# A change to a kernel

A Trainium2 kernel in Tile. Each change is traced through the code before it is run; then its result is given, and at the end why.

## The inputs

From the reference program:

~~~python
D_MODEL = 1024
BATCH = 1
SEQ = 512
DEPTH = 1
MOBA_HEADS = 8
MOBA_HEAD_DIM = 64
MOBA_BLOCK = 256
MOBA_TOPK = 3
MOBA_Q_CHUNK = 16
RET_HEADS = 8
RET_QK_DIM = 64
RET_V_DIM = 128
RET_CHUNK = 128
D_FF = 4 * D_MODEL
ROPE_THETA = 10000.0
EPS = 1e-6
MOBA_W = MOBA_HEADS * MOBA_HEAD_DIM
RET_QK_W = RET_HEADS * RET_QK_DIM
RET_V_W = RET_HEADS * RET_V_DIM
IN_SPLITS = (MOBA_W, MOBA_W, MOBA_W, RET_QK_W, RET_QK_W, RET_V_W, RET_V_W, D_MODEL, D_MODEL)
IN_WIDTH = 3 * MOBA_W + 2 * RET_QK_W + 2 * RET_V_W + 2 * D_MODEL
N_ADA = 6
kernel_name = "hybrid_moba_retention_adaln_block"
_drawn_inputs = setup_inputs
def setup_inputs(seed: int = 0) -> dict:
    key = jax.random.key(seed)
    ks = jax.random.split(key, 16)
    f32 = jnp.float32
    def nrm(k, shape, fan_in):
        return jax.random.normal(k, shape, f32) * (fan_in ** -0.5)
    return {
        "x": jax.random.normal(ks[0], (BATCH, SEQ, D_MODEL), f32),
        "c": jax.random.normal(ks[1], (BATCH, D_MODEL), f32),
        "ln1_w": 1.0 + 0.02 * jax.random.normal(ks[2], (DEPTH, D_MODEL), f32),
        "ln2_w": 1.0 + 0.02 * jax.random.normal(ks[3], (DEPTH, D_MODEL), f32),
        "w_ada": nrm(ks[4], (DEPTH, D_MODEL, N_ADA * D_MODEL), D_MODEL),
        "b_ada": 0.02 * jax.random.normal(ks[5], (DEPTH, N_ADA * D_MODEL), f32),
        "w_in": nrm(ks[6], (DEPTH, D_MODEL, IN_WIDTH), D_MODEL),
        "ret_gn_w": 1.0 + 0.02 * jax.random.normal(ks[7], (DEPTH, RET_V_W), f32),
        "w_moba_o": nrm(ks[8], (DEPTH, MOBA_W, D_MODEL), MOBA_W),
        "w_ret_o": nrm(ks[9], (DEPTH, RET_V_W, D_MODEL), RET_V_W),
        "w_out": nrm(ks[10], (DEPTH, D_MODEL, D_MODEL), D_MODEL),
        "w_ff1": nrm(ks[11], (DEPTH, D_MODEL, D_FF), D_MODEL),
        "w_ff2": nrm(ks[12], (DEPTH, D_FF, D_MODEL), D_FF),
        "final_norm_w": 1.0 + 0.02 * jax.random.normal(ks[13], (D_MODEL,), f32),
    }
def setup_inputs(seed=0):
    import zlib
    import numpy as np
    out = dict(_drawn_inputs(seed))
    spreads = {}
    factors = {'ln1_w': 5.173, 'ln2_w': 13.841, 'ret_gn_w': 21.781, 'final_norm_w': 7.516}
    for name, (base, spread) in spreads.items():
        noise = np.random.default_rng([zlib.crc32(name.encode()), seed]).standard_normal(out[name].shape)
        drawn = base * np.exp(spread * noise) if base else spread * noise
        out[name] = __import__('jax').numpy.asarray(drawn.astype(out[name].dtype))
    for name, factor in factors.items():
        out[name] = (out[name] * factor).astype(out[name].dtype)
    return out
~~~

## The kernel

This version passes the check below. Parts that the changes do not touch are left out, as marked.

~~~python
from collections import deque
from contextlib import ExitStack, nullcontext
import concourse.bass as bass
import concourse.tile as tile
from concourse import bass_utils, mybir
from concourse._compat import with_exitstack
F32 = mybir.dt.float32
F32R = mybir.dt.float32r
AF = mybir.ActivationFunctionType
ALU = mybir.AluOpType
AX = mybir.AxisListType
P = 128
D = 1024
S = 512
NT = S // P
NK = D // P
DFF = 4096
HD = 64
EPS = 1e-6
MQ, MK, MV, RQ, RK, RV, RG, GA, GR = 0, 512, 1024, 1536, 2048, 2560, 3584, 4608, 5632
@with_exitstack
def block_kernel(
# ... lines 23 to 29 left out
    b_ada: bass.AP,
    w_in: bass.AP,
    ret_gn_w: bass.AP,
    w_moba_o: bass.AP,
    w_ret_o: bass.AP,
    w_out: bass.AP,
    w_ff1: bass.AP,
    w_ff2: bass.AP,
    final_norm_w: bass.AP,
    k_rope: bass.AP,
    k_decay: bass.AP,
    k_cap: bass.AP,
    k_ident: bass.AP,
    out: bass.AP,
):
    nc = tc.nc
    w_ada, w_in, w_moba_o, w_ret_o, w_out, w_ff1, w_ff2 = (
        w[0] for w in (w_ada, w_in, w_moba_o, w_ret_o, w_out, w_ff1, w_ff2)
    )
    xs, outs = x[0], out[0]
    ACT, DVE, POOL, PE = nc.scalar, nc.vector, nc.gpsimd, nc.tensor
    dma = nc.sync.dma_start
    def pool(name, side="left"):
        stack = ExitStack()
        p = stack.enter_context(tc.tile_pool(name=name, bufs=1, side=side, reuse_waits="tile"))
        return stack, p
    psum = ctx.enter_context(tc.tile_pool(name="psum", bufs=1, space=bass.MemoryType.PSUM))
    def ps(tag):
        return psum.tile([P, 512], F32, name=f"ps_{tag}", tag=tag, bufs={"acc": 4, "S": 2, "PT": 1, "O": 1}[tag])
    g_stack, G = pool("G")
    ctx.enter_context(g_stack)
    h_stack, H = pool("H")
    hh = [H.tile([P, S], F32R, name=f"hh{j}", tag=f"hh{j}") for j in range(NK)]
    hl = [H.tile([P, S], F32R, name=f"hl{j}", tag=f"hl{j}") for j in range(NK)]
    z_stack, Z = pool("Z", "right")
    vm_stack, VM = pool("VM", "right")
    st_stack, ST = pool("start")
    ident = G.tile([P, P], F32, name="ident")
    dma(ident, k_ident)
    crow = ST.tile([8, P], F32, name="crow")
    dma(crow, c[0].rearrange("(a b) -> a b", b=P))
    params = ST.tile([72, P], F32, name="params")
    cap = G.tile([P, P], F32, name="cap")
    def load_params():
        for row, src in ((0, ln1_w), (8, ln2_w), (16, ret_gn_w), (24, b_ada)):
            n = src.shape[1] // P
            dma(params[row : row + n, :], src[0].rearrange("(a b) -> a b", b=P))
        dma(cap, k_cap)
    ones = G.tile([P, P], F32R, name="ones")
    ones32 = ST.tile([P, P], F32, name="ones32")
    POOL.memset(ones32, 1.0)
    DVE.tensor_copy(ones, ones32)
    mhalf = G.tile([P, 1], F32, name="mhalf")
    POOL.memset(mhalf, -0.5)
    epsc = G.tile([P, 1], F32, name="epsc")
    POOL.memset(epsc, EPS)
    c_ps = ps("O")
    PE.transpose(c_ps[:, :8], crow, ident[:8, :8])
    ccol = ST.tile([P, 8], F32, name="ccol")
    DVE.tensor_copy(ccol, c_ps[:, :8])
    csig = ST.tile([P, 8], F32, name="csig")
    ACT.activation(csig, ccol, AF.Sigmoid)
    cact = G.tile([P, 8], F32, name="cact")
    DVE.tensor_mul(cact, ccol, csig)
    cols = G.tile([P, 72], F32, name="cols")
    cols1 = G.tile([P, 72], F32, name="cols1")
    def param_columns():
        cols_ps = ps("O")
        PE.transpose(cols_ps[:, :72], params, ident[:72, :72])
        DVE.tensor_copy(cols, cols_ps[:, :72])
        DVE.tensor_scalar_add(cols1, cols, 1.0)
    def ln1c(j):
        return cols[:, j : j + 1]
    def ln2c(j):
        return cols[:, 8 + j : 9 + j]
    def gnc(j):
        return cols[:, 16 + j : 17 + j]
    def badac(i, j, plus1=False):
        return (cols1 if plus1 else cols)[:, 24 + 8 * i + j : 25 + 8 * i + j]
    pieces = [0]
    def load_raw(parts, width=1024):
        raw = G.tile([P, 1024], F32, name="raw", tag="raw", bufs=3)
        for view, src in parts:
            dma(view(raw), src)
        return raw
    def load_w(parts, width=1024, lo_engine=None, pool=G):
        raw = load_raw(parts)
        hi = pool.tile([P, 1024], F32R, name="whi", tag="whi", bufs=4 if pool is G else 2)
        lo = pool.tile([P, 1024], F32R, name="wlo", tag="wlo", bufs=4 if pool is G else 2)
        ACT.activation(hi[:, :width], raw[:, :width], AF.Copy)
        pieces[0] += 1
        eng = lo_engine or POOL
        eng.tensor_sub(lo[:, :width], raw[:, :width], hi[:, :width].bitcast(F32))
        return hi, lo
    def v3(t, n):
        return t.rearrange("p (k n) -> p k n", n=n)
    def rows(w, k0, nk, c0, n):
        return w[k0 * P : (k0 + nk) * P, c0 : c0 + n].rearrange("(k p) n -> p k n", p=P)
    def load_256(w, k0, c0):
        hi, lo = load_w([(lambda t: v3(t, 256), rows(w, k0, 4, c0, 256))])
        return v3(hi, 256), v3(lo, 256)
    def load_pair(w, k0, ca, cb):
        hi, lo = load_w(
            [
                (lambda t: v3(t, 256)[:, :, 0:P], rows(w, k0, 4, ca, P)),
                (lambda t: v3(t, 256)[:, :, P:256], rows(w, k0, 4, cb, P)),
            ]
        )
        return v3(hi, 256), v3(lo, 256)
    def load_512(w, k0, c0):
        hi, lo = load_w([(lambda t: v3(t, 512), rows(w, k0, 2, c0, 512))])
        return v3(hi, 512), v3(lo, 512)
    def mm3(o, lh, ll, rh, rl, first, last):
        PE.matmul(o, lh, rh, start=first, stop=False)
        PE.matmul(o, lh, rl, start=False, stop=False)
        PE.matmul(o, ll, rh, start=False, stop=last)
    def split(src, hi, lo, eh, el):
        if eh is ACT:
            ACT.activation(hi, src, AF.Copy)
        else:
            eh.tensor_copy(hi, src)
        return el.tensor_sub(lo, src, hi.bitcast(F32)).ins
    def token_rstd(work, ss, t, tag):
        r = work.tile([P, 2], F32, name="rstd", tag=tag, bufs=4)
        POOL.tensor_scalar(r[:, 0:1], ss, 1.0 / D, EPS, op0=ALU.mult, op1=ALU.add)
        POOL.tensor_tensor(r[:, 1:2], r[:, 0:1], mhalf, op=ALU.pow)
        return r[:, 1:2]
    def ada_cols(hi, lo, n0, dst):
        PE.matmul(dst, hi[:, n0 : n0 + P], ones[:, 0:2], start=True, stop=False)
        PE.matmul(dst, lo[:, n0 : n0 + P], ones[:, 0:2], start=False, stop=True)
    acc_mv = [ps("acc") for _ in range(NT)]
    acc_q0, acc_k0 = ps("S"), ps("S")
    wada_v = w_ada.rearrange("(k p) (i n) -> p k i n", p=P, n=D)
    def load_ada(j, parts=((0, 8),)):
        t = ST.tile([P, 8, 2, P], F32, name="wada", tag="wada", bufs=3)
        for k0, k1 in parts:
            for i in range(2):
                dma(t[:, k0:k1, i, :], wada_v[:, k0:k1, i, j * P : (j + 1) * P])
        return t
    xt = [ST.tile([P, D], F32, name=f"x{t}") for t in range(NT)]
    wada0 = load_ada(0)
    for t in range(NT):
        dma(xt[t], xs[t * P : (t + 1) * P, :])
        if t == 0:
            load_params()
    param_columns()
    for t in range(NT):
        sq = ST.tile([P, D], F32, name="sq", tag="sq", bufs=1)
        ss = ST.tile([P, 1], F32, name="ss", tag="ss", bufs=4)
# ... lines 179 to 181 left out
    def shift_scale(j, wa):
        acc = ST.tile([P, 256], F32, name="adaacc", tag="adaacc", bufs=2)
        wav = wa.rearrange("p k a n -> p k (a n)")
        DVE.tensor_scalar(acc, wav[:, 0, :], cact[:, 0:1], None, op0=ALU.mult)
        for k in range(1, 8):
            DVE.scalar_tensor_tensor(acc, wav[:, k, :], cact[:, k : k + 1], acc, op0=ALU.mult, op1=ALU.add)
        ahi = ST.tile([P, 256], F32R, name="adahi", tag="adahi", bufs=2)
        alo = ST.tile([P, 256], F32R, name="adalo", tag="adalo", bufs=2)
        split(acc, ahi, alo, ACT, DVE)
        cp = ps("O")
        ada_cols(ahi, alo, 0, cp[:, 0:2])
        ada_cols(ahi, alo, P, cp[:, 2:4])
        return cp
    def load_first(j):
        return load_w(
            [
                (lambda t: t[:, 0:512], w_in[j * P : (j + 1) * P, MV : MV + 512]),
                (lambda t: t[:, 512:640], w_in[j * P : (j + 1) * P, MQ : MQ + P]),
                (lambda t: t[:, 640:768], w_in[j * P : (j + 1) * P, MK : MK + P]),
            ],
            768,
            POOL,
        )
    def h_tile(j, cp):
        mod = ST.tile([P, 2], F32, name="mod", tag="mod", bufs=3)
        DVE.tensor_scalar(mod[:, 0:1], cp[:, 0:1], badac(0, j), None, op0=ALU.add)
        DVE.tensor_scalar(mod[:, 1:2], cp[:, 2:3], badac(1, j, True), ln1c(j), op0=ALU.add, op1=ALU.mult)
        tp = ps("PT")
        for t in range(NT):
            PE.transpose(tp[:, t * P : (t + 1) * P], xt[t][:, j * P : (j + 1) * P], ident)
        h32 = ST.tile([P, S], F32, name="h32", tag="h32", bufs=2)
        ACT.activation(h32, tp, AF.Identity, bias=mod[:, 0:1], scale=mod[:, 1:2])
        split(h32, hh[j], hl[j], ACT, DVE)
    w = load_first(0)
    ada = [wada0, load_ada(1)]
    cps = [shift_scale(0, ada[0])]
    ada.append(load_ada(2))
    cps.append(shift_scale(1, ada[1]))
    h_tile(0, cps[0])
    for j in range(NK):
        hi, lo = w
        if j + 3 < NK:
            ada.append(load_ada(j + 3))
        if j + 1 < NK:
            w = load_first(j + 1)
        if j + 2 < NK:
            cps.append(shift_scale(j + 2, ada[j + 2]))
        if j + 1 < NK:
            h_tile(j + 1, cps[j + 1])
        for t in range(NT):
            ts = slice(t * P, (t + 1) * P)
            mm3(acc_mv[t], hh[j][:, ts], hl[j][:, ts], hi[:, 0:512], lo[:, 0:512], j == 0, j == NK - 1)
        for a, c0 in ((acc_q0, 512), (acc_k0, 640)):
            mm3(a, hi[:, c0 : c0 + P], lo[:, c0 : c0 + P], hh[j], hl[j], j == 0, j == NK - 1)
    st_stack.close()
    a1_stack, A1 = pool("A1")
    def tmp32(name):
        tag, bufs = {
            "sw": ("rt", 2), "roped": ("rt", 2), "tmp": ("hd", 1), "osq": ("hd", 1), "sig": ("sig", 2),
        }.get(name, ("sig", 2))
        return A1.tile([P, S], F32, name=name, tag=tag, bufs=bufs)
    def proj_chunks(accs, ws, nk, bh, bl):
        for g, (hi, lo) in enumerate(ws):
            for i in range(2):
                if not accs[i:]:
                    accs.append(ps("acc"))
                cs = slice(i * P, (i + 1) * P)
                for k4 in range(4):
                    k = 4 * g + k4
                    mm3(accs[i], hi[:, k4, cs], lo[:, k4, cs], bh[k], bl[k], k == 0, k == nk - 1)
                yield
    def proj_256(w, c0, nk, bh, bl):
        accs = []
        for _ in proj_chunks(accs, [load_256(w, k0, c0) for k0 in range(0, nk, 4)], nk, bh, bl):
            pass
        return accs
    queue = deque()
    def fill(n):
        while n and queue:
            for task in list(queue)[:2]:
                if task not in primed:
                    primed.append(task)
                    next(task)
            if next(queue[0], "done") == "done":
                queue.popleft()
            else:
                n -= 1
    primed = []
    def project_256(w, c0, nk, bh, bl, end):
        ws = [load_256(w, k0, c0) for k0 in range(0, nk, 4)]
        yield
        accs, n = [], 0
        for _ in proj_chunks(accs, ws, nk, bh, bl):
            n += 1
            if n == nk // 2:
                end(accs)
            yield
    def project_pair(i):
        c0, c1 = (MQ, MK) if i < 4 else (RQ, RK)
        j = i % 4
        ws = [load_pair(w_in, k0, c0 + j * P, c1 + j * P) for k0 in (0, 4)]
        yield
        pair[i] = []
        yield from proj_chunks(pair[i], ws, NK, hh, hl)
    pair = {0: (acc_q0, acc_k0)}
    def rope(a, tab):
        sw, t = tmp32("sw"), tmp32("roped")
        for q0, q1 in ((0, 32), (32, 0), (64, 96), (96, 64)):
            ACT.activation(sw[q0 : q0 + 32, :], a[q1 : q1 + 32, :], AF.Copy)
        DVE.tensor_mul(t, a, tab[:, 0, :])
        POOL.tensor_mul(sw, sw, tab[:, 1, :])
        DVE.tensor_add(t, t, sw)
        return t
    def stack_q(t):
        q = A1.tile([P, 2, S], F32R, name="qs", tag="qs", bufs=2)
        for s in range(2):
            own, other = slice(64 * s, 64 * s + 64), slice(64 - 64 * s, 128 - 64 * s)
            DVE.tensor_copy(q[own, s, :], t[own, :])
            DVE.tensor_sub(q[other, s, :], t[own, :], q[own, s, :].bitcast(F32))
        return q
    def stack_k(t):
        kh = A1.tile([P, 2, S], F32R, name="kh", tag="kh", bufs=2)
        kl = A1.tile([P, S], F32R, name="kl", tag="kl", bufs=2)
        for s in range(2):
            own, other = slice(64 * s, 64 * s + 64), slice(64 - 64 * s, 128 - 64 * s)
            DVE.tensor_copy(kh[own, s, :], t[own, :])
            DVE.tensor_copy(kh[other, s, :], t[own, :])
            DVE.tensor_sub(kl[own, :], t[own, :], kh[own, s, :].bitcast(F32))
        return kh, kl
    def rope_table(i):
        tab = A1.tile([P, 2, S], F32, name="rope", tag="rope", bufs=1)
        dma(tab, k_rope[i].rearrange("a p s -> p a s"))
        return tab
    vm = []
    for t in range(NT):
        v = VM.tile([P, 8, P], F32R, name=f"vm{t}")
        src = acc_mv[t].rearrange("p (h d) -> p h d", d=HD)
        ACT.activation(v[:, :, 0:HD], src, AF.Copy)
        DVE.tensor_sub(v[:, :, HD:P], src, v[:, :, 0:HD].bitcast(F32))
        vm.append(v)
    ah, al = [None] * 4, [None] * 4
    qk = [None] * 8
    tabs = {}
    def rotate_q(i):
        qk[i] = [stack_q(rope(pair[i][0], tabs[i // 4]))]
    def rotate_k(i):
        qk[i] += stack_k(rope(pair[i][1], tabs[i // 4]))
        if i == 3:
            tabs[1] = rope_table(1)
    tabs[0] = rope_table(0)
    probs = [[None] * NT for _ in range(8)]
    def moba_scores(h, t):
        q, kh, kl = qk[h // 2]
        s, pb = h % 2, 64 * (h % 2)
        own = slice(pb, pb + 64)
        n = (t + 1) * P
        ts = slice(t * P, n)
        sc = ps("S")
        PE.matmul(sc[:, :n], q[:, s, ts], kh[:, s, :n], start=True, stop=False)
        PE.matmul(sc[:, :n], q[own, s, ts], kl[own, :n], start=False, stop=True)
        pr = A1.tile([P, S], F32, name="pr", tag="pr", bufs=4)
        st = A1.tile([P, 8], F32, name="stat", tag="stat", bufs=6)
        DVE.tensor_tensor(sc[:, ts], sc[:, ts], cap, op=ALU.min)
        if t >= 2:
            ACT.activation(pr[:, 0:256], sc[:, 0:256], AF.Copy, scale=1.0 / 256, accum_out=st[:, 0:1])
            DVE.tensor_scalar(st[:, 1:2], st[:, 0:1], 0.0, 0.0, op0=ALU.mult, op1=ALU.is_equal)
            DVE.tensor_scalar(st[:, 2:3], st[:, 1:2], -0.5, 2e38, op0=ALU.add, op1=ALU.mult)
            DVE.tensor_scalar(st[:, 3:4], st[:, 2:3], 3.4, None, op0=ALU.mult)
            DVE.tensor_scalar(sc[:, 0:256], sc[:, 0:256], st[:, 3:4], None, op0=ALU.min)
        DVE.tensor_reduce(st[:, 4:5], sc[:, :n], axis=AX.X, op=ALU.max)
        DVE.tensor_scalar(st[:, 5:6], st[:, 4:5], -0.125, None, op0=ALU.mult)
        ACT.activation(pr[:, :n], sc[:, :n], AF.Exp, bias=st[:, 5:6], scale=0.125, accum_out=st[:, 6:7])
        DVE.reciprocal(st[:, 7:8], st[:, 6:7])
        DVE.tensor_scalar(pr[:, :n], pr[:, :n], st[:, 7:8], None, op0=ALU.mult)
        probs[h][t] = pr
    def split_tiles(src, n, el):
        th = A1.tile([P, S], F32R, name="th", tag="th", bufs=2)
        tl = A1.tile([P, S], F32R, name="tl", tag="tl", bufs=2)
        last = split(src[:, :n], th[:, :n], tl[:, :n], ACT, el)
        return th, tl, last
    def moba_turn(h, kt):
        pt = ps("PT")
        for t in range(kt, NT):
            PE.transpose(pt[:, (t - kt) * P : (t - kt + 1) * P], probs[h][t][:, kt * P : (kt + 1) * P], ident)
        return split_tiles(pt, S - kt * P, DVE)
    attns = {}
    def moba_values(h, kt, o, th, tl):
        n = S - kt * P
        PE.matmul(o[:, kt * P :], vm[kt][:, h, :], th[:, :n], start=kt == 0, stop=False)
        PE.matmul(o[:, kt * P :], vm[kt][:, h, :], tl[:, :n], start=False, stop=kt == NT - 1)
        if kt < NT - 1:
            return
        p, s = divmod(h, 2)
        if s == 0:
            attns[p] = A1.tile([P, S], F32, name="attn", tag="attn_var", bufs=1)
        tmp = tmp32("tmp")
        ACT.activation(tmp[0:HD, :], o[64:128, :], AF.Copy)
        DVE.tensor_add(attns[p][64 * s : 64 * s + 64, :], o[0:64, :], tmp[0:HD, :])
        if s == 1:
            ah[p] = Z.tile([P, S], F32R, name=f"ah{p}", tag=f"a{p}")
            al[p] = Z.tile([P, S], F32R, name=f"al{p}", tag=f"a{p + 4}")
            split(attns[p], ah[p], al[p], DVE, POOL)
    vs = {}
    def ret_values(p):
        ws = [load_256(w_in, k0, RV + p * 256) for k0 in (0, 4)]
        yield
        vs[p] = []
        for t in range(NT):
            if t % 2 == 0:
                a = ps("acc")
            ts = slice(t * P, (t + 1) * P)
            for k in range(NK):
                hi, lo = (ws[k // 4][z][:, k % 4, :] for z in range(2))
                mm3(a[:, t % 2 * 256 : t % 2 * 256 + 256], hh[k][:, ts], hl[k][:, ts], hi, lo, k == 0, k == NK - 1)
            if t % 2:
                src = a.rearrange("p (t e) -> p t e", e=P)
                mu = A1.tile([P, 4], F32, name="mu", tag="mu", bufs=2)
                DVE.tensor_reduce(mu, src, axis=AX.X, op=ALU.add)
                DVE.tensor_scalar(mu, mu, -1.0 / P, None, op0=ALU.mult)
                v32 = tmp32("v32")
                v3d = v32.rearrange("p (t e) -> p t e", e=P)
                DVE.tensor_add(v3d, src, mu.rearrange("p (h o) -> p h o", o=1).to_broadcast([P, 4, P]))
                vh = Z.tile([P, S], F32R, name="vh", tag="v", bufs=8)
                vl = Z.tile([P, S], F32R, name="vl", tag="v", bufs=8)
                split(v32, vh, vl, ACT, POOL)
                vs[p].append((vh, vl))
            yield
    eh = A1.tile([P, 224], F32R, name="eh")
    es = A1.tile([P, 4], F32R, name="es")
    e32 = tmp32("e32")
    POOL.memset(e32, 0.0)
    POOL.memset(e32[:, 96:97], 1.0)
    for i in range(4):
        POOL.memset(e32[32 * i : 32 * i + 1, 256 + i : 257 + i], 1.0)
    DVE.tensor_copy(es, e32[:, 256:260])
    DVE.tensor_copy(eh, e32[:, 0:224])
    gate = [None] * 8
    def ret_gate(i2):
        def end(accs):
            for i, a in enumerate(accs):
                h = 2 * i2 + i
                gate[h] = Z.tile([P, S], F32, name=f"gate{h}", tag=f"z{h}")
                ACT.activation(gate[h], a, AF.Copy)
        return project_256(w_in, RG + i2 * 256, NK, hh, hl, end)
    def ret_silu(h):
        sig = tmp32("sig")
        ACT.activation(sig, gate[h], AF.Sigmoid)
        DVE.scalar_tensor_tensor(gate[h], gate[h], gnc(h), sig, op0=ALU.mult, op1=ALU.mult)
    def decay_table(h):
        dec = A1.tile([P, S], F32, name="dec", tag="dec", bufs=2)
        dma(dec, k_decay[h])
        return dec
    decs = {}
    def ret_scores(h, kt):
        q, kh, kl = qk[4 + h // 2]
        s, pb = h % 2, 64 * (h % 2)
        own = slice(pb, pb + 64)
        if kt == 0 and h < 7:
            decs[h + 1] = decay_table(h + 1)
        n = S - kt * P
        js = slice(kt * P, (kt + 1) * P)
        sc = ps("S")
        PE.matmul(sc[:, :n], kh[:, s, js], q[:, s, kt * P :], start=True, stop=False)
        PE.matmul(sc[:, :n], kl[own, js], q[own, s, kt * P :], start=False, stop=True)
        pr = A1.tile([P, S], F32, name="pr", tag="pr", bufs=4)
        DVE.tensor_mul(pr[:, :n], sc[:, :n], decs[h][:, :n])
        return split_tiles(pr, n, DVE)
    def ret_out(h, kt, o, th, tl):
        s, n = h % 2, S - kt * P
        vh, vl = (v[:, (kt % 2) * 256 + s * P : (kt % 2) * 256 + (s + 1) * P] for v in vs[h // 2][kt // 2])
        PE.matmul(o[:, kt * P :], vh, th[:, :n], start=kt == 0, stop=False)
        PE.matmul(o[:, kt * P :], vh, tl[:, :n], start=False, stop=False)
        PE.matmul(o[:, kt * P :], vl, th[:, :n], start=False, stop=kt == NT - 1)
        if kt < NT - 1:
            return None
        sq = tmp32("osq")
        ACT.activation(sq, o, AF.Square)
        DVE.tensor_mul(gate[h], gate[h], o)
        sh = A1.tile([P, S], F32R, name="sh", tag="pr", bufs=4)
        sl = A1.tile([P, S], F32R, name="sl", tag="pr", bufs=4)
        split(sq, sh, sl, ACT, DVE)
        return sh, sl
    def ret_variance(h, sh, sl):
        if h % 4 == 0:
            var[h // 4] = A1.tile([P, S], F32, name="var", tag="attn_var", bufs=1)
            POOL.memset(var[h // 4], 1.0)
        row = 32 * (h % 4)
        vp = ps("PT")
        pick = eh[:, 96 - row : 224 - row]
        PE.matmul(vp, pick, sh, start=True, stop=False)
        PE.matmul(vp, pick, sl, start=False, stop=True)
        ACT.activation(var[h // 4][row : row + 1, :], vp[row : row + 1, :], AF.Copy)
    var, rstd_rows = {}, {}
    zh, zl = [None] * 8, [None] * 8
    def ret_rstd(g):
        DVE.tensor_scalar(var[g], var[g], 1.0 / P, EPS, op0=ALU.mult, op1=ALU.add)
        ACT.activation(var[g], var[g], AF.Sqrt)
        DVE.reciprocal(var[g], var[g])
        rh = A1.tile([P, S], F32R, name="rh", tag="pr", bufs=4)
        rl = A1.tile([P, S], F32R, name="rl", tag="pr", bufs=4)
        split(var[g], rh, rl, ACT, DVE)
        rstd_rows[g] = rh, rl
    def ret_norm(h):
        rh, rl = rstd_rows[h // 4]
        pick = es[:, h % 4 : h % 4 + 1].to_broadcast([P, P])
        rp = ps("PT")
        PE.matmul(rp, pick, rh, start=True, stop=False)
        PE.matmul(rp, pick, rl, start=False, stop=True)
        zf = tmp32("zf")
        DVE.tensor_mul(zf, gate[h], rp)
        zh[h] = Z.tile([P, S], F32R, name=f"zh{h}", tag=f"z{h}")
        zl[h] = Z.tile([P, S], F32R, name=f"zl{h}", tag=f"a{h}")
        split(zf, zh[h], zl[h], ACT, POOL)
    mod2 = G.tile([P, 2, 8], F32, name="mod2")
    def ada_steps(work, which, eng, dst=None):
        todo = [(i, n0, k2) for i in which for n0 in range(0, D, 256) for k2 in range(4)]
        raws = []
        def load(step):
            i, n0, k2 = step
            raws.append(work.tile([P, 2, 256], F32, name="ada_raw", tag="ada_raw", bufs=2))
            dma(raws[-1], rows(w_ada, 2 * k2, 2, i * D + n0, 256))
        def finish(i, n0, hi, lo):
            cp = ps("acc")
            if dst is not None:
                PE.matmul(cp[:, 0:256], ones, hi, start=True, stop=False)
                PE.matmul(cp[:, 0:256], ones, lo, start=False, stop=True)
                DVE.tensor_add(dst[:, n0 : n0 + 256], dst[:, n0 : n0 + 256], cp[:, 0:256])
                return
            for n in range(2):
                ada_cols(hi, lo, n * P, cp[:, 2 * n : 2 * n + 2])
            for n in range(2):
                j = n0 // P + n
                col = cp[:, 2 * n : 2 * n + 1]
                if i == 3:
                    DVE.tensor_scalar(mod2[:, 0, j : j + 1], col, badac(3, j), None, op0=ALU.add)
                else:
                    DVE.tensor_scalar(mod2[:, 1, j : j + 1], col, badac(4, j, True), ln2c(j), op0=ALU.add, op1=ALU.mult)
        done = None
        for step in todo[:2]:
            load(step)
        after = yield
        for s_, (i, n0, k2) in enumerate(todo):
            raw = raws[s_]
            if k2 == 0:
                acc = work.tile([P, 256], F32, name="ada_acc", tag="ada_acc", bufs=1)
            with tc.issue_after(after) if after is not None else nullcontext():
                if k2 == 0:
                    eng.tensor_scalar(acc, raw[:, 0, :], cact[:, 0:1], None, op0=ALU.mult)
                else:
                    eng.scalar_tensor_tensor(
                        acc, raw[:, 0, :], cact[:, 2 * k2 : 2 * k2 + 1], acc, op0=ALU.mult, op1=ALU.add
                    )
                eng.scalar_tensor_tensor(
                    acc, raw[:, 1, :], cact[:, 2 * k2 + 1 : 2 * k2 + 2], acc, op0=ALU.mult, op1=ALU.add
                )
            if s_ + 2 < len(todo):
                load(todo[s_ + 2])
            if done:
                finish(*done)
                done = None
            if k2 == 3:
                hi = work.tile([P, 256], F32R, name="ada_hi", tag="ada_hi", bufs=1)
                lo = work.tile([P, 256], F32R, name="ada_lo", tag="ada_lo", bufs=1)
                split(acc, hi, lo, ACT, DVE)
                done = (i, n0, hi, lo)
            after = yield
        finish(*done)
    def advance(steps, after=None):
        try:
            steps.send(after)
        except StopIteration:
            pass
    def drain(steps):
        for _ in steps:
            pass
    ma, sgr = [None] * 8, [None] * 8
    def moba_out(i2):
        sig = []
        def gates(accs):
            for a in accs:
                sig.append(tmp32("sig"))
                ACT.activation(sig[-1], a, AF.Sigmoid)
        def outs_(accs):
            for i, a in enumerate(accs):
                ma[2 * i2 + i] = MA.tile([P, S], F32, name=f"ma{2 * i2 + i}")
                DVE.tensor_mul(ma[2 * i2 + i], sig[i], a)
        return (
            project_256(w_in, GA + i2 * 256, NK, hh, hl, gates),
            project_256(w_moba_o, i2 * 256, 4, ah, al, outs_),
        )
    def ret_sig(i2):
        def end(accs):
            for i, a in enumerate(accs):
                sgr[2 * i2 + i] = Z.tile([P, S], F32, name="sgr", tag="v", bufs=8)
                ACT.activation(sgr[2 * i2 + i], a, AF.Sigmoid)
        return project_256(w_in, GR + i2 * 256, NK, hh, hl, end)
    queue += [
        project_pair(1), ret_gate(0), project_pair(2), ret_gate(1), project_pair(3), ret_gate(2),
        project_pair(4), ret_values(0), ret_gate(3),
    ]
    rotate_q(0)
    rotate_k(0)
    for t in (3, 2, 1, 0):
        moba_scores(0, t)
        fill(1)
    for h in range(8):
        o = ps("O")
        for kt in range(NT):
            th, tl, _ = moba_turn(h, kt)
            if h < 7:
                moba_scores(h + 1, (3, 2, 1, 0)[kt])
            if h % 2 == 0 and kt == 0:
                rotate_q(h // 2 + 1)
            elif h % 2 == 0 and kt == 2:
                rotate_k(h // 2 + 1)
            fill(1)
            moba_values(h, kt, o, th, tl)
    vm_stack.close()
    ma_stack, MA = pool("MA", "right")
    queue += [project_pair(5), ret_values(1), *moba_out(0), *moba_out(1)]
    queue += [project_pair(6), ret_values(2), *moba_out(2), *moba_out(3)]
    queue += [project_pair(7), ret_values(3), *(ret_sig(i2) for i2 in range(4))]
    decs[0] = decay_table(0)
    background = ada_steps(A1, (3, 4), DVE)
    next(background)
    steps = [(h, kt) for h in range(8) for kt in range(NT)]
    ahead = ret_scores(0, 0)
    squares = None
    for i, (h, kt) in enumerate(steps):
        if kt == 0:
            o = ps("O")
            ret_silu(h)
        th, tl, _ = ahead
        if i + 1 < len(steps):
            ahead = ret_scores(*steps[i + 1])
        if squares is not None and kt == 0:
            ret_variance(h - 1, *squares)
        if h % 2 == 0 and kt == 3 and h < 6:
            rotate_q(5 + h // 2)
        elif h % 2 == 1 and kt == 1 and h < 6:
            rotate_k(5 + h // 2)
        if h == 4 and kt == 1:
            ret_rstd(0)
        if h == 5:
            ret_norm(kt)
        fill((3 if kt % 2 else 2) if h < 4 else 1)
        squares = ret_out(h, kt, o, th, tl)
        advance(background)
    ret_variance(7, *squares)
    fill(2)
    ret_rstd(1)
    fill(3)
    for h in range(4, 8):
        ret_norm(h)
        fill(1)
    fill(100)
    drain(background)
    a1_stack.close()
    m_stack, M = pool("M")
    g1 = M.tile([P, D], F32, name="g1")
    dma(g1, b_ada[0:1, 2 * D : 3 * D].to_broadcast([P, D]))
    mh = [M.tile([P, S], F32R, name=f"mh{j}") for j in range(NK)]
    ml = [M.tile([P, S], F32R, name=f"ml{j}") for j in range(NK)]
    a2_stack, A2 = pool("A2")
    merged = []
    def merge(i2):
        for i, a in enumerate(proj_256(w_ret_o, i2 * 256, NK, zh, zl)):
            k = 2 * i2 + i
            DVE.tensor_mul(sgr[k], sgr[k], a)
            m32 = A2.tile([P, S], F32, name="m32", tag="m32", bufs=2)
            DVE.tensor_add(m32, ma[k], sgr[k])
            merged.append(ACT.activation(mh[k], m32, AF.Copy).ins)
            DVE.tensor_sub(ml[k], m32, mh[k].bitcast(F32))
            advance(background)
            advance(background)
    wo0 = [ps("S"), ps("S"), ps("PT"), ps("O")]
    background = ada_steps(A2, (2,), DVE, g1)
    next(background)
    merge(0)
    for i2 in range(4):
        if i2 < 3:
            merge(i2 + 1)
        hi, lo = load_512(w_out, 2 * i2, 0)
        for k in (2 * i2, 2 * i2 + 1):
# ... lines 666 to 674 left out
    for t in range(NT):
        x2.append(B.tile([P, D], F32, name=f"x2_{t}"))
        dma(x2[t], xs[t * P : (t + 1) * P, :])
    g2 = B.tile([P, D], F32, name="g2")
    fw = B.tile([P, D], F32, name="fw")
# ... lines 680 to 682 left out
    h2h = H2.tile([P, NK, S], F32R, name="h2h")
    h2l = H2.tile([P, NK, S], F32R, name="h2l")
    w2_stack, W2 = pool("W2")
    def residual(work, t, half, a, g):
        hs = slice(half * 512, (half + 1) * 512)
        u = work.tile([P, 512], F32, name="u", tag="u", bufs=4)
        DVE.tensor_mul(u, a, g[:, hs])
        DVE.tensor_add(x2[t][:, hs], x2[t][:, hs], u)
    def load_late(k):
        raw = load_raw([(lambda t: t[:, 0:512], w_out[k * P : (k + 1) * P, 512:D])])
        hi = H.tile([P, 512], F32R, name=f"woh{k}", tag=f"hh{k}")
        lo = H.tile([P, 512], F32R, name=f"wol{k}", tag=f"hl{k}")
        with tc.issue_after(merged[4 + k // 2]):
            split(raw[:, 0:512], hi, lo, ACT, POOL)
        return hi, lo
# ... lines 698 to 700 left out
    for t in range(NT):
        ts = slice(t * P, (t + 1) * P)
        a = ps("acc")
# ... lines 704 to 707 left out
        y2 = W2.tile([P, D], F32, name="y2", tag="y2", bufs=2)
        ss = W2.tile([P, 1], F32, name="ss2", tag="ss2", bufs=2)
# ... lines 710 to 712 left out
        r = W2.tile([P, 2], F32, name="rs2", tag="rs2", bufs=2)
# ... lines 714 to 716 left out
        h32 = W2.tile([P, NK, P], F32, name="h2_32", tag="h2_32", bufs=2)
        for jg in range(2):
            tp = ps("S")
# ... lines 720 to 736 left out
    act = [FF.tile([P, S], F32, name=f"act{n}") for n in range(DFF // P)]
    def ff1_part(a, ws, i, cs):
        for k in range(NK):
            hi, lo = (ws[k // 4][z][:, k % 4, i * P : (i + 1) * P] for z in range(2))
            mm3(a[:, cs], hi, lo, h2h[:, k, cs], h2l[:, k, cs], k == 0, k == NK - 1)
    def ff1_end(a, n):
        r = FF.tile([P, S], F32, name="relu", tag="relu", bufs=2)
        ACT.activation(r, a, AF.Relu)
        POOL.tensor_mul(act[n], r, r)
    background = ada_steps(FF, (5,), DVE, g2)
# ... lines 747 to 749 left out
        accs = [ps("acc") for _ in range(2)]
# ... lines 751 to 768 left out
    yo = [[ps("acc") for _ in range(NT)], [ps("S"), ps("S"), ps("PT"), ps("O")]]
    nf = DFF // P
    LAST = 4
    def ff2_step(t, k, w, a, last=False):
        ts = slice(t * P, (t + 1) * P)
        (whi, wlo), (fh, fl) = w, a
        for half in range(2):
            hs = slice(half * 512, (half + 1) * 512)
            mm3(yo[half][t], fh[:, ts], fl[:, ts], whi[:, hs], wlo[:, hs], k == 0, last and half == 1)
    held = []
    for k in range(nf):
        w = load_w([(lambda t: t, w_ff2[k * P : (k + 1) * P, :])], pool=F2 if k >= nf - 2 else G)
        fh = F2.tile([P, S], F32R, name="fh", tag="fh", bufs=6)
        fl = F2.tile([P, S], F32R, name="fl", tag="fl", bufs=6)
# ... lines 783 to 788 left out
    def final(t, parts):
        ts = slice(t * P, (t + 1) * P)
        ss = F2.tile([P, 4], F32, name="ss3", tag="ss3", bufs=2)
        y = F2.tile([P, D], F32, name="y3", tag="y3", bufs=2)
        for i, (c0, c1) in enumerate(parts):
            cs, own = slice(c0, c1), c1 - c0 < 512
            a = ps("acc")[:, : c1 - c0] if own else yo[c0 // 512][t]
            for k, (whi, wlo), (fh, fl) in held:
                mm3(a, fh[:, ts], fl[:, ts], whi[:, cs], wlo[:, cs], own and k == nf - LAST, k == nf - 1)
            u = F2.tile([P, 512], F32, name="u3", tag="u", bufs=4)
# ... lines 799 to 809 left out
        def scale():
            r = F2.tile([P, 2], F32, name="rs3", tag="rs3", bufs=2)
            ACT.activation(r[:, 0:1], ss[:, len(parts) - 1 : len(parts)], AF.Sqrt, bias=ss[:, 0:1], scale=1.0 / D)
            DVE.reciprocal(r[:, 1:2], r[:, 0:1])
            o0, o1 = y[:, 0:512], y[:, 512:D]
            if t == NT - 1:
                DVE.tensor_scalar(o0, o0, r[:, 1:2], None, op0=ALU.mult)
            else:
                ACT.activation(o0, o0, AF.Copy, scale=r[:, 1:2])
            dma(outs[t * P : (t + 1) * P, 0:512], o0)
            ACT.activation(o1, o1, AF.Copy, scale=r[:, 1:2])
            (ACT.dma_start if t == NT - 1 else dma)(outs[t * P : (t + 1) * P, 512:D], o1)
# ... lines 822 to 830 left out
_INS = [
# ... lines 832 to 834 left out
_OUTS = [((1, 512, 1024), "float32")]
# ... lines 836 to 843 left out
    rope = np.zeros((2, 2, 128, 512), f)
# ... lines 845 to 847 left out
        rope[i, 0] = np.concatenate([co] * 4, 0)
        rope[i, 1] = np.concatenate([-si, si, -si, si], 0)
# ... lines 850 to 856 left out
def kernel(**inputs):
# ... lines 858 to 865 left out
    for name, a in (given | _constants()).items():
        arrays[f"in_{name}_dram"] = a
        args.append(nc.dram_tensor(f"in_{name}_dram", a.shape, _mybir.dt.from_np(a.dtype), kind="ExternalInput").ap())
    for i, (shape, dtype) in enumerate(_OUTS):
        dt = _mybir.dt.from_np(_np.dtype(dtype))
        args.append(nc.dram_tensor(f"out_{i}_dram", shape, dt, kind="ExternalOutput").ap())
# ... lines 872 to 877 left out
~~~

## The check

Each version is built for the chip and then run in the instruction-level simulator with its race detector on. The run must end, and the outputs must be finite and agree with the reference within bounds. A version can fail by a data race, a semaphore race, a deadlock, NaN or inf, wrong values, a read of memory that it has not written, or a refusal by the build. The simulator fills memory that was never written with NaN and refuses most reads of bytes that still belong to an earlier tile. Tile gives a tile its slot at its first write; tiles of one tag take their slots in the order in which the code first writes them, while other ready work may be reordered; a deadlock over slots is found when the kernel is built. The race detector takes semaphore waits and drains, with what follows from them, as order. Queue order serves between TensorE's matmuls and transposes, except in the row-tile case below; on another engine it does not order a compute instruction's write after an earlier compute instruction's read, whatever the distance. It also counts as data races, when nothing orders them, two engines on one PSUM bank and 32-partition quadrant, reads included; two matmuls from different row tiles of one tiling mode into one bank and quadrant; and two Pool instructions in which different Q7 cores both read or both write the same 16 partitions, the cores being counted from each operand's start partition. A wait on an engine's compute instruction covers its earlier compute instructions. Most reads of SBUF or PSUM bytes last written under another tensor's name are refused, padding included.

## Change 1, to the kernel above

~~~diff
--- before.py
+++ after.py
@@ -53,9 +53,17 @@
         stack = ExitStack()
         p = stack.enter_context(tc.tile_pool(name=name, bufs=1, side=side, reuse_waits="tile"))
         return stack, p
-    psum = ctx.enter_context(tc.tile_pool(name="psum", bufs=1, space=bass.MemoryType.PSUM))
+    banks = {}
+    def open_psum(name, **tags):
+        stack = ExitStack()
+        banks["pool"] = stack.enter_context(
+            tc.tile_pool(name=name, bufs=1, space=bass.MemoryType.PSUM, reuse_waits="tile")
+        )
+        banks["tags"] = tags
+        return stack
     def ps(tag):
-        return psum.tile([P, 512], F32, name=f"ps_{tag}", tag=tag, bufs={"acc": 4, "S": 2, "PT": 1, "O": 1}[tag])
+        return banks["pool"].tile([P, 512], F32, name=f"ps_{tag}", tag=tag, bufs=banks["tags"][tag])
+    psum = open_psum("psum1", acc=3, S=3, PT=1, O=1)
     g_stack, G = pool("G")
     ctx.enter_context(g_stack)
     h_stack, H = pool("H")
@@ -157,7 +165,7 @@
     def ada_cols(hi, lo, n0, dst):
         PE.matmul(dst, hi[:, n0 : n0 + P], ones[:, 0:2], start=True, stop=False)
         PE.matmul(dst, lo[:, n0 : n0 + P], ones[:, 0:2], start=False, stop=True)
-    acc_mv = [ps("acc") for _ in range(NT)]
+    acc_mv = [ps("acc"), ps("acc"), ps("acc"), ps("S")]
     acc_q0, acc_k0 = ps("S"), ps("S")
     wada_v = w_ada.rearrange("(k p) (i n) -> p k i n", p=P, n=D)
     def load_ada(j, parts=((0, 8),)):
@@ -255,7 +263,7 @@
         for _ in proj_chunks(accs, [load_256(w, k0, c0) for k0 in range(0, nk, 4)], nk, bh, bl):
             pass
         return accs
-    queue = deque()
+    queue, primed = deque(), []
     def fill(n):
         while n and queue:
             for task in list(queue)[:2]:
@@ -266,48 +274,68 @@
                 queue.popleft()
             else:
                 n -= 1
-    primed = []
+    def project(load, nk, bh, bl, end):
+        ws = [load(k0) for k0 in range(0, nk, 4)]
+        yield
+        for i in range(2):
+            a = ps("acc")
+            cs = slice(i * P, (i + 1) * P)
+            for k in range(nk):
+                hi, lo = ws[k // 4]
+                mm3(a, hi[:, k % 4, cs], lo[:, k % 4, cs], bh[k], bl[k], k == 0, k == nk - 1)
+                if k == nk - 1:
+                    end(i, a)
+                if k % 2:
+                    yield
     def project_256(w, c0, nk, bh, bl, end):
-        ws = [load_256(w, k0, c0) for k0 in range(0, nk, 4)]
-        yield
-        accs, n = [], 0
-        for _ in proj_chunks(accs, ws, nk, bh, bl):
-            n += 1
-            if n == nk // 2:
-                end(accs)
-            yield
+        return project(lambda k0: load_256(w, k0, c0), nk, bh, bl, end)
     def project_pair(i):
         c0, c1 = (MQ, MK) if i < 4 else (RQ, RK)
         j = i % 4
-        ws = [load_pair(w_in, k0, c0 + j * P, c1 + j * P) for k0 in (0, 4)]
-        yield
-        pair[i] = []
-        yield from proj_chunks(pair[i], ws, NK, hh, hl)
-    pair = {0: (acc_q0, acc_k0)}
-    def rope(a, tab):
+        return project(
+            lambda k0: load_pair(w_in, k0, c0 + j * P, c1 + j * P), NK, hh, hl,
+            lambda part, a: (rotate_k if part else rotate_q)(i, a),
+        )
+    later = deque()
+    def do_later(n):
+        for _ in range(min(n, len(later))):
+            later.popleft()()
+    def rope(a, tab, stack):
         sw, t = tmp32("sw"), tmp32("roped")
-        for q0, q1 in ((0, 32), (32, 0), (64, 96), (96, 64)):
-            ACT.activation(sw[q0 : q0 + 32, :], a[q1 : q1 + 32, :], AF.Copy)
-        DVE.tensor_mul(t, a, tab[:, 0, :])
-        POOL.tensor_mul(sw, sw, tab[:, 1, :])
-        DVE.tensor_add(t, t, sw)
-        return t
-    def stack_q(t):
+        blocks = ((0, 32), (32, 0), (64, 96), (96, 64))
+        def swap(bs):
+            for q0, q1 in bs:
+                ACT.activation(sw[q0 : q0 + 32, :], a[q1 : q1 + 32, :], AF.Copy)
+        def first():
+            swap(blocks[:2])
+            DVE.tensor_mul(t, a, tab[:, 0, :])
+        def second():
+            swap(blocks[2:])
+            POOL.tensor_mul(sw, sw, tab[:, 1, :])
+        later.extend((first, second, lambda: DVE.tensor_add(t, t, sw)))
+        stack(t)
+    def halves(s):
+        return slice(64 * s, 64 * s + 64), slice(64 - 64 * s, 128 - 64 * s)
+    def stack_q(i, t):
         q = A1.tile([P, 2, S], F32R, name="qs", tag="qs", bufs=2)
-        for s in range(2):
-            own, other = slice(64 * s, 64 * s + 64), slice(64 - 64 * s, 128 - 64 * s)
+        def part(s):
+            own, other = halves(s)
             DVE.tensor_copy(q[own, s, :], t[own, :])
             DVE.tensor_sub(q[other, s, :], t[own, :], q[own, s, :].bitcast(F32))
-        return q
-    def stack_k(t):
+        later.extend((lambda: part(0), lambda: part(1)))
+        qk[i] = [q]
+    def stack_k(i, t):
         kh = A1.tile([P, 2, S], F32R, name="kh", tag="kh", bufs=2)
         kl = A1.tile([P, S], F32R, name="kl", tag="kl", bufs=2)
-        for s in range(2):
-            own, other = slice(64 * s, 64 * s + 64), slice(64 - 64 * s, 128 - 64 * s)
+        def copies(s):
+            own, other = halves(s)
             DVE.tensor_copy(kh[own, s, :], t[own, :])
             DVE.tensor_copy(kh[other, s, :], t[own, :])
+        def rest(s):
+            own, _ = halves(s)
             DVE.tensor_sub(kl[own, :], t[own, :], kh[own, s, :].bitcast(F32))
-        return kh, kl
+        later.extend((lambda: copies(0), lambda: rest(0), lambda: copies(1), lambda: rest(1)))
+        qk[i] += [kh, kl]
     def rope_table(i):
         tab = A1.tile([P, 2, S], F32, name="rope", tag="rope", bufs=1)
         dma(tab, k_rope[i].rearrange("a p s -> p a s"))
@@ -322,12 +350,12 @@
     ah, al = [None] * 4, [None] * 4
     qk = [None] * 8
     tabs = {}
-    def rotate_q(i):
-        qk[i] = [stack_q(rope(pair[i][0], tabs[i // 4]))]
-    def rotate_k(i):
-        qk[i] += stack_k(rope(pair[i][1], tabs[i // 4]))
+    def rotate_q(i, a):
+        rope(a, tabs[i // 4], lambda t: stack_q(i, t))
+    def rotate_k(i, a):
+        rope(a, tabs[i // 4], lambda t: stack_k(i, t))
         if i == 3:
-            tabs[1] = rope_table(1)
+            later.append(lambda: tabs.update({1: rope_table(1)}))
     tabs[0] = rope_table(0)
     probs = [[None] * NT for _ in range(8)]
     def moba_scores(h, t):
@@ -393,6 +421,8 @@
             for k in range(NK):
                 hi, lo = (ws[k // 4][z][:, k % 4, :] for z in range(2))
                 mm3(a[:, t % 2 * 256 : t % 2 * 256 + 256], hh[k][:, ts], hl[k][:, ts], hi, lo, k == 0, k == NK - 1)
+                if k == 3:
+                    yield
             if t % 2:
                 src = a.rearrange("p (t e) -> p t e", e=P)
                 mu = A1.tile([P, 4], F32, name="mu", tag="mu", bufs=2)
@@ -417,11 +447,10 @@
     DVE.tensor_copy(eh, e32[:, 0:224])
     gate = [None] * 8
     def ret_gate(i2):
-        def end(accs):
-            for i, a in enumerate(accs):
-                h = 2 * i2 + i
-                gate[h] = Z.tile([P, S], F32, name=f"gate{h}", tag=f"z{h}")
-                ACT.activation(gate[h], a, AF.Copy)
+        def end(i, a):
+            h = 2 * i2 + i
+            gate[h] = Z.tile([P, S], F32, name=f"gate{h}", tag=f"z{h}")
+            ACT.activation(gate[h], a, AF.Copy)
         return project_256(w_in, RG + i2 * 256, NK, hh, hl, end)
     def ret_silu(h):
         sig = tmp32("sig")
@@ -557,55 +586,58 @@
     ma, sgr = [None] * 8, [None] * 8
     def moba_out(i2):
         sig = []
-        def gates(accs):
-            for a in accs:
-                sig.append(tmp32("sig"))
-                ACT.activation(sig[-1], a, AF.Sigmoid)
-        def outs_(accs):
-            for i, a in enumerate(accs):
-                ma[2 * i2 + i] = MA.tile([P, S], F32, name=f"ma{2 * i2 + i}")
-                DVE.tensor_mul(ma[2 * i2 + i], sig[i], a)
+        def gates(i, a):
+            sig.append(tmp32("sig"))
+            ACT.activation(sig[i], a, AF.Sigmoid)
+        def outs_(i, a):
+            ma[2 * i2 + i] = MA.tile([P, S], F32, name=f"ma{2 * i2 + i}")
+            DVE.tensor_mul(ma[2 * i2 + i], sig[i], a)
         return (
             project_256(w_in, GA + i2 * 256, NK, hh, hl, gates),
             project_256(w_moba_o, i2 * 256, 4, ah, al, outs_),
         )
     def ret_sig(i2):
-        def end(accs):
-            for i, a in enumerate(accs):
-                sgr[2 * i2 + i] = Z.tile([P, S], F32, name="sgr", tag="v", bufs=8)
-                ACT.activation(sgr[2 * i2 + i], a, AF.Sigmoid)
+        def end(i, a):
+            sgr[2 * i2 + i] = Z.tile([P, S], F32, name="sgr", tag="v", bufs=8)
+            ACT.activation(sgr[2 * i2 + i], a, AF.Sigmoid)
         return project_256(w_in, GR + i2 * 256, NK, hh, hl, end)
     queue += [
-        project_pair(1), ret_gate(0), project_pair(2), ret_gate(1), project_pair(3), ret_gate(2),
-        project_pair(4), ret_values(0), ret_gate(3),
+        project_pair(1), ret_gate(0), ret_gate(1), project_pair(2), ret_gate(2), project_pair(3), ret_gate(3),
+        project_pair(4), ret_values(0), ret_values(1),
     ]
-    rotate_q(0)
-    rotate_k(0)
+    rotate_q(0, acc_q0)
+    rotate_k(0, acc_k0)
+    do_later(100)
+    pinned = tc.manual_schedule(engines={mybir.EngineType.PE})
+    pinned.__enter__()
+    fill(6)
     for t in (3, 2, 1, 0):
         moba_scores(0, t)
-        fill(1)
+        fill(2)
+        do_later(2)
+    fill(2)
     for h in range(8):
         o = ps("O")
         for kt in range(NT):
             th, tl, _ = moba_turn(h, kt)
             if h < 7:
                 moba_scores(h + 1, (3, 2, 1, 0)[kt])
-            if h % 2 == 0 and kt == 0:
-                rotate_q(h // 2 + 1)
-            elif h % 2 == 0 and kt == 2:
-                rotate_k(h // 2 + 1)
-            fill(1)
+            fill(2)
+            do_later(2)
             moba_values(h, kt, o, th, tl)
     vm_stack.close()
     ma_stack, MA = pool("MA", "right")
-    queue += [project_pair(5), ret_values(1), *moba_out(0), *moba_out(1)]
-    queue += [project_pair(6), ret_values(2), *moba_out(2), *moba_out(3)]
-    queue += [project_pair(7), ret_values(3), *(ret_sig(i2) for i2 in range(4))]
+    mo = [t for i2 in range(4) for t in moba_out(i2)]
+    gr = [ret_sig(i2) for i2 in range(4)]
+    queue += [
+        project_pair(5), *mo[0:4], project_pair(6), ret_values(2), *mo[4:8], project_pair(7), ret_values(3), *gr,
+    ]
     decs[0] = decay_table(0)
     background = ada_steps(A1, (3, 4), DVE)
     next(background)
     steps = [(h, kt) for h in range(8) for kt in range(NT)]
     ahead = ret_scores(0, 0)
+    fill(2)
     squares = None
     for i, (h, kt) in enumerate(steps):
         if kt == 0:
@@ -614,28 +646,32 @@
         th, tl, _ = ahead
         if i + 1 < len(steps):
             ahead = ret_scores(*steps[i + 1])
-        if squares is not None and kt == 0:
-            ret_variance(h - 1, *squares)
-        if h % 2 == 0 and kt == 3 and h < 6:
-            rotate_q(5 + h // 2)
-        elif h % 2 == 1 and kt == 1 and h < 6:
-            rotate_k(5 + h // 2)
-        if h == 4 and kt == 1:
+        fill(1)
+        do_later(2)
+        squares = ret_out(h, kt, o, th, tl)
+        fill(3 if h < 5 else 1)
+        if kt == 0 and h:
+            ret_variance(h - 1, *last)
+        if kt == 3:
+            last = squares
+        if h == 4 and kt == 2:
             ret_rstd(0)
         if h == 5:
             ret_norm(kt)
-        fill((3 if kt % 2 else 2) if h < 4 else 1)
-        squares = ret_out(h, kt, o, th, tl)
         advance(background)
-    ret_variance(7, *squares)
     fill(2)
+    ret_variance(7, *last)
+    fill(4)
     ret_rstd(1)
-    fill(3)
+    fill(5)
     for h in range(4, 8):
         ret_norm(h)
-        fill(1)
+        fill(2)
     fill(100)
     drain(background)
+    pinned.__exit__(None, None, None)
+    psum.close()
+    ctx.enter_context(open_psum("psum2", acc=4, S=2, PT=1, O=1))
     a1_stack.close()
     m_stack, M = pool("M")
     g1 = M.tile([P, D], F32, name="g1")
~~~

### Trace

1. Hunks in order.
- `open_psum`/`ps`: one PSUM pool becomes two in turn. `psum1` has acc=3, S=3, PT=1, O=1, and `psum2` has acc=4, S=2, PT=1, O=1, each 8 banks.
- `acc_mv`: three acc tiles and one S tile; `acc_q0`, `acc_k0` stay on S.
- `primed` moves up. `project` replaces the bodies of `project_256` and `project_pair`, yields every two k, and calls `end(i, a)` per part.
- `later`/`do_later`: rope and stack become queued closures on tags rt, qs, kh, kl. `qk[i]` is filled at once.
- `rotate_q`/`rotate_k` take the accumulator, and `rope_table(1)` is queued.
- `ret_values`: an extra yield at k == 3. The callbacks of `ret_gate`, `moba_out`, `ret_sig` become per part.
- Queue order, fill counts, `do_later(2)` calls, `manual_schedule` on PE, `ret_variance` through `last`, and the pool swap at the end.

2. Banks. Does the opening fit? `acc_mv` takes 3 acc + 1 S, q0/k0 take 2 S, `h_tile` uses PT and `shift_scale` uses O: 3+3+1+1 = 8 banks of 2 KiB, all of PSUM. The next `ps("S")` is in `moba_scores(0, 3)`, and the S tile of `acc_mv[3]` is last read by the `vm` loop, earlier in code. This closes.

3. Units of `fill`. A unit is one yield after priming. `project` with nk = 8 yields at k = 1, 3, 5, 7 in two parts, 8 units; with nk = 4 it has 4. `ret_values` yields twice for each of 4 t, 8 units. `end` runs at k == nk − 1, so a pair pushes its q work on its unit 4 and its k work on its unit 8.
The q push is `first, second, add` plus two parts, 5 items. The k push is 3 plus `copies(0), rest(0), copies(1), rest(1)`, 7 items. Popping a finished task does not use up `n`.

4. Question: in the MoBA phase, is every `qk[i]` written before its scores are issued? Ten tasks of 8 make 80 units: pair1 1–8, gates 9–24, pair2 25–32, gate2 33–40, pair3 41–48, gate3 49–56, pair4 57–64, values 65–80. The fills are 6 + 4·2 + 2 + 32·2 = 80, so the queue ends level.
- Pair1: 12 items, 8 done in the four score trips and 4 by h=0, kt=1. Its first reader is `moba_scores(2, 3)` at h=1, kt=0. Closes.
- Pair2: unit 28 falls at h=1, kt=1. Six trips of 2 end at h=2, kt=2; the reader is at h=3. Closes.
- Pair3: 13 items with the rope table. They start at h=3, kt=1 and end at h=4, kt=3; the reader is at h=5. Closes.
- Pair4: q is pushed at unit 60, h=5, kt=1, and `tabs[1]` exists since h=4, kt=3. The 12 items end at h=6, kt=2, before `ret_scores(0, 0)`. Closes.

5. The same question for the retention phase. The queue is pair5 1–8, `mo[0:4]` 9–32 (8+4+8+4), pair6 33–40, values 41–48, `mo[4:8]` 49–72, pair7 73–80, values 81–88, `gr` 89–120. The count starts at 2 from `fill(2)`. Each step with h < 5 does `fill(1)`, `do_later(2)`, `ret_out`, `fill(3)`, so after step s = 4h + kt the count is 2 + 4(s+1).
`ahead = ret_scores(*steps[i + 1])` comes before that step's `do_later(2)`.

6. Pair5. Unit 4 falls in step 0, in `fill(3)`. Step 1 does 2 items, then unit 8 pushes 7 more. Steps 1 to 6 do 12 items. The first reader, `ret_scores(2, 0)`, is issued in step 7 (h=1, kt=3). All 12 are done, with no item to spare.

7. Pair6. After step 7 the count is 34. Step 8 does unit 35 before and 36–38 after `do_later`, so q is pushed in step 8. In step 9 unit 39 comes first, 2 items run, then unit 40 pushes k. Steps 9 to 14 do 12 items. `ret_scores(4, 0)` is issued in step 15 (h=3, kt=3). Closes, again with none spare.

8. Pair7. After step 17 the count is 2 + 72 = 74. Step 18 does unit 75, then 76–78 after its `do_later`, so `rotate_q(7, a)` is pushed there. Step 19 does unit 79 and 2 items (`first`, `second` of q), then unit 80 runs `rotate_k(7, a)`: 3 + 7 = 10 remain. Step 20 leaves 8, step 21 leaves 6, step 22 leaves 4.
Step 23 is h=5, kt=3, and it begins with `ahead = ret_scores(6, 0)`, using `q, kh, kl = qk[4 + h // 2]`, which is `qk[7]`.
The four items left are `copies(0), rest(0), copies(1), rest(1)`: every write of this `kh` and `kl`.

9. Could another line have written them? `qk[i] += [kh, kl]` ran in step 19, so the unpacking gets three tiles and raises nothing. `kh` and `kl` come from fresh `A1.tile` calls in `stack_k`, and their only writers are `copies` and `rest`. The printed `do_later` calls are the `do_later(100)`, the two MoBA ones and the one in this loop, which in step 23 comes after the scores.
So `PE.matmul(sc[:, :n], kh[:, s, js], q[:, s, kt * P :], ...)` and the following matmul with `kl[own, js]` are traced before any write to those tiles. Tile derives dependences from the order of the code, so the later copies become writes after these reads, not their producers. No semaphore can make the value arrive.
The q side is complete: its two parts were done in steps 20 and 21.

10. Can the unit count be wrong enough to rescue it? All 12 items would have to finish by step 22, so the q push would have to come by step 16, at unit 70 or earlier. Pair7 starts at unit 73 because 8+24+8+8+24 = 72. The exhausted `ret_values(1)` left at the head costs no unit, and priming costs none.

11. Remaining places. `last` is assigned at kt == 3 before `if kt == 0 and h` uses it, which closes. Tag pr with `sh`, `sl` held longer and `rh`, `rl` live at h=5: four slots are full until `ret_variance(4)`, and `scores(5, 1)` needs a fifth only for its DVE write. The PE work up to that variance does not need that `pr`, so no cycle appears here.
The deferred rope closures keep an acc bank until `second` has run; acc has 3 banks and the next task needs only one at a time. The rt pair is released in order by `add` and the stack parts.

12. New operands: `swap` reads PSUM on ACT, the Pool multiply has both inputs in SBUF (the Trainium skill's PSUM page bars GpSimd from PSUM), and the stack parts keep their engines and shapes. The reopening of PSUM comes after `drain(background)`. How `manual_schedule` behaves is not shown.

13. Weighing. The read of `kh`/`kl` for pair 7 in step 23 follows from trace order alone and is certain on every schedule. The forecast is a refused read of tiles without a writer, met at `ret_scores(6, 0)`. The builder might instead report it as a slot cycle or an error of its own, which leaves some weight on D and H.

Verdict before the run: it reads memory that it has not written, or goes out of bounds (chance of passing: 4 in 100).

### Result

The version read memory that it had not written, or went out of bounds.

~~~text
RuntimeError: Attempt to read data for sbuf tensor kh_3678 (id: 636) accessed memory that's potentially conflicting with
  - kh_2530 (line 328, id: 433)
~~~

## Trying a fix

Steps 8 and 9 found it: `kh_3678` is the key tile of pair 7, unwritten when `ret_scores(6, 0)` reads it; `kh_2530` likely is pair 5's, two allocations earlier in that tag. All 12 items must run by step 22, so the retention loop's `do_later` needs three per step.

~~~diff
--- before.py
+++ after.py
@@ -648,5 +648,5 @@
             ahead = ret_scores(*steps[i + 1])
         fill(1)
-        do_later(2)
+        do_later(3)
         squares = ret_out(h, kt, o, th, tl)
         fill(3 if h < 5 else 1)
~~~

Step 19 runs three query items, leaving 2 plus 7; steps 20, 21 and 22 run all nine, before the read in step 23. Pairs 5 and 6 finish earlier too. No unit of `fill` moves, no tile is added, and pair 7's first writes still follow pair 5's last read in step 14. The risk is a second fault that this stop hid, or a slot cycle under the pinned PE order that the patch's changed order of the code brings. Chance of passing: 72 in 100.

The patched version passed the check.

The run confirms that the refused read is gone; no slot cycle appeared, and the patched version was not run on a chip. It cures the fault, since the twelve items end in step 22 with none to spare. "needs three per step" is too strong: only steps 19 to 22 count for pair 7, and they need twelve items between them, not three each. The reader still has no guard, so another change of fill counts can bring the fault back; a `do_later(100)` at the head of `ret_scores` would trace every closure already queued before the read, though not one that `fill` has not yet pushed. That form was not run. Rotation work is spread over fewer steps.

## Why change 1 failed

The deciding rule comes from the check's text: most reads of bytes that still belong to an earlier tile are refused, and this matmul's read of `kh` is one of them. Tile takes a read's producers from the writes traced before it. In the kernel before the change `rotate_q` and `rotate_k` traced their writes at once, so no later reader could overtake them.

A chip would compute with another pair's keys: by the code, the writes come after the read. Not run.

The trace in hindsight. Steps 8 and 9 decided it, and their counts hold. Pairs 5 and 6 do finish in steps 6 and 14, before their readers in steps 7 and 15. Step 10 sets its bound one unit too low: step 17 does unit 71 in `fill(1)` before its `do_later(2)`, so a q push at unit 71 would still finish by step 22. The actual unit 76 is too late either way, so the verdict stands.

The message settles the doubt of step 13: the build found no slot cycle, and the error was a read of an earlier tile's bytes. The patched version passed, which fits step 11, where no cycle was found on tag pr. Step 12 left `manual_schedule` open, and the verdict did not rest on it.

To carry over. When writes become queued closures drained a few per step while the tile handle is published at once, count the closures still queued at each reader, for every pair, with the reader's place before or after that step's drain.
